# A change to a kernel

A Trainium2 kernel in raw Bass. Each change is traced through the code before it is run; then its result is given, and at the end why.

## The inputs

From the reference program:

~~~python
D_MODEL = 1024
BATCH = 1
SEQ = 256
DEPTH = 2
HEAD_DIM = 64
A_WIDTH = D_MODEL // 2
A_HEADS = A_WIDTH // HEAD_DIM
CHUNK = 128
B_WIDTH = D_MODEL // 2
CONV_WIDTH = 31
IN_WIDTH = 2 * A_WIDTH + 2 * B_WIDTH
ATTN_HEADS = D_MODEL // HEAD_DIM
DILATED_PATTERNS = ((128, 1), (512, 4), (2048, 16))
BLOCK = 128
ROPE_THETA = 10000.0
D_FF = 2816
FFN_CONV_WIDTH = 3
EPS = 1e-6
NEG = -1e30
DEPTH_2 = 1
N_BRANCH = 3
BRANCH_WIDTH = 512
SSM_HEADS = 8
SSM_HEAD_DIM = 64
SSM_INNER = 512
SSM_GROUPS = 2
SSM_STATE = 128
SSM_CONV = 4
SSD_CHUNK = 128
SSM_XBC = SSM_INNER + 2 * SSM_GROUPS * SSM_STATE
SB_HEADS = 4
SB_HEAD_DIM = 128
SB_INNER = 512
SB_BLOCK = 128
GDN_HEADS = 4
GDN_HEAD_DIM = 128
GDN_INNER = 512
GDN_CONV = 4
GDN_CHUNK = 64
MOE_GROUPS = 4
EXPERTS_PER_GROUP = 8
N_EXPERTS = 32
MOE_TOP_K = 2
EXPERT_FF = 512
MOE_BLOCK = 128
IN_SPLITS = (SSM_INNER, SSM_XBC, SSM_HEADS, 3 * SB_INNER, 3 * GDN_INNER, GDN_HEADS, GDN_HEADS, GDN_INNER, N_BRANCH * D_MODEL)
def setup_inputs(seed=0):
    out = dict(first_inputs(seed))
    for name, value in second_inputs(seed + 1).items():
        if name != "x":
            out[name + "_2"] = value
    return out
def setup_inputs(seed=0):
    import zlib
    import numpy as np
    out = dict(_drawn_inputs(seed))
    spreads = {}
    factors = {'even_b_in': 2.859,
     'even_v_ln_g': 6.631,
     'even_v_ln_b': 7.511,
     'even_b_s': 4.526,
     'even_conv_ln_g': 4.176,
     'even_conv_ln_b': 5.17,
     'odd_norm_g': 6.122,
     'ffn_norm_g': 2.906,
     'ffn_conv_b': 2.672,
     'norm_mix_2': 7.35,
     'norm_ffn_2': 6.083,
     'ssm_conv_b_2': 32.589,
     'ssm_d_2': 64.0,
     'ssm_norm_2': 29.573,
     'sb_q_norm_2': 8.0,
     'sb_k_norm_2': 8.0,
     'gdn_norm_2': 8.0,
     'b_group_2': 64.0,
     'b_router_2': 8.0}
    for name, (base, spread) in spreads.items():
        noise = np.random.default_rng([zlib.crc32(name.encode()), seed]).standard_normal(out[name].shape)
        drawn = base * np.exp(spread * noise) if base else spread * noise
        out[name] = jnp.asarray(drawn.astype(out[name].dtype))
    for name, factor in factors.items():
        out[name] = (out[name] * factor).astype(out[name].dtype)
    return out
~~~

## The kernel

This version passes the check below. Parts that the changes do not touch are left out, as marked.

~~~python
from contextlib import ExitStack
import numpy as np
import concourse.bass as bass
from concourse import mybir
F32 = mybir.dt.float32
F32R = mybir.dt.float32r
I32 = mybir.dt.int32
ALU = mybir.AluOpType
ACT = mybir.ActivationFunctionType
AX = mybir.AxisListType.X
ds = bass.ds
P = 128
T = 256
NT = T // P
D = 1024
KD = D // P
HALF = 512
KH = HALF // P
CONV = 31
FF = 2816
KF = FF // P
HEADS = 16
HD = 64
EPS = 1e-6
NEG = -1e30
RING = 4
ADA = 24
ARING = 3
E = 32
EG = 4
# ... lines 31 to 34 left out
LN_PANELS = 16
OUT0 = LN_PANELS
QKV1 = OUT0 + KD + 3 * KF
OUT1 = QKV1 + 3 * KD
BLOCK2 = OUT1 + KD + 3 * KF
PANELS = BLOCK2 + 40 + 36 + KD
def is_split(n):
    return OUT0 <= n < BLOCK2
# ... lines 43 to 50 stand in the diff
             ("ffn_cb", 2 * 44), ("final_norm", 8), ("c", 8), ("b_ada", 48), ("norm_mix", 8), ("norm_ffn", 8),
             ("ssm_cw", 32), ("ssm_cb", 8), ("ssm_norm", 4), ("ssm_d", 4), ("sb_qn", 1), ("sb_kn", 1),
             ("gdn_cw", 48), ("gdn_norm", 1)]
    at, out = 0, {}
# ... lines 55 to 58 left out
def const_arrays():
# ... lines 60 to 90 left out
    for n in range(6):
        b = 1 << n
        low = (j // (2 * b) == t // (2 * b)) & (j // b % 2 == 1) & (t // b % 2 == 0)
        if n == 0:
# ... lines 95 to 103 stand in the diff
    def __call__(self, sem, k=1):
        self.n[sem.name] = self.n.get(sem.name, 0) + k
        return self.now(sem)
    def now(self, sem):
        return self.n.get(sem.name, 0)
class Arena:
    def __init__(self, tensor, size):
        self.t, self.at, self.size = tensor, 0, size
    def take(self, n):
        self.at += n
        assert self.at <= self.size, self.at
        return self.t[:, self.at - n:self.at]
def program(nc, A, out):
    cols, ncols = col_layout()
    consts = const_arrays()
    ctx = ExitStack()
    with ctx:
        def sb(name, shape, dt=F32):
            return ctx.enter_context(nc.sbuf_tensor(name, shape, dt))
        def sem(name):
            return ctx.enter_context(nc.semaphore(name))
        x = sb("x", [P, KD, T])
        h = sb("h", [P, KD, T])
        sq = sb("sq", [P, KD, T])
        rs = sb("rs", [P, 4, T])
        cat = sb("cat", [P, KD, T])
        ring = sb("ring", [P, RING, D])
        colp = sb("colp", [P, ncols])
        nconst = sum(v.shape[1] for v in consts.values())
        cst = sb("cst", [P, nconst])
        rows = sb("rows", [P, NROWS])
# ... lines 135 to 139 left out
        K, at = {}, 0
        for name, v in consts.items():
            K[name] = cst[:, at:at + v.shape[1]]
            at += v.shape[1]
# ... lines 144 to 152 stand in the diff
            aring = sb1("aring", [P, ARING, 2 * D])
# ... lines 154 to 160 stand in the diff
            sgf = sb1("sgf", [P, 2, T])
        arena_t = sb("arena", [P, ARENA])
        lin = [ctx.enter_context(nc.psum_tensor(f"lin{b}", [P, 512], F32)) for b in range(4)]
        stat = ctx.enter_context(nc.psum_tensor("stat", [P, 4, T], F32))
        mixp = ctx.enter_context(nc.psum_tensor("mixp", [P, 4, T], F32))
        consts_loaded = sem("consts_loaded")
        extra_loaded = sem("extra_loaded")
        panel_loaded = [sem(f"panel_loaded{b}") for b in range(RING)]
        panel_done = sem("panel_done")
        w_hi_ready = sem("w_hi_ready")
        w_split = sem("w_split")
        w_split_pool = sem("w_split_pool")
        r_split = sem("r_split")
        bank_free = [sem(f"bank_free{b}") for b in range(4)]
        sq_ready = sem("sq_ready")
        sums_ready = sem("sums_ready")
        ln_done = sem("ln_done")
        rs_ready = sem("rs_ready")
        mean_ready = sem("mean_ready")
        centred = sem("centred")
        h_ready = sem("h_ready")
        dve_step = sem("dve_step")
        act_step = sem("act_step")
        tap0_done = sem("tap0_done")
# ... lines 185 to 190 stand in the diff
        mixed_ready = sem("mixed_ready")
        ya_ready = sem("ya_ready")
        yb_normed = sem("yb_normed")
        yb_ready = sem("yb_ready")
# ... lines 195 to 211 left out
        mod_read = sem("mod_read")
# ... lines 213 to 245 left out
        S2.at = mark
# ... lines 247 to 271 left out
        class Panels:
            def __init__(self, eng):
                self.eng, self.n, self.free = eng, 0, [0] * 4
            def done(self, j=0, it=None, per=RING):
                self.eng.wait_ge(panel_done, self.n + j + 1 if it is None else it * per + (self.n + j + 1))
                return (self.n + j) % RING
            def taken(self, j, it=None, per=1):
                b = (self.n + j) % RING
                v = self.free[b] + j // RING + 1
                self.eng.wait_ge(bank_free[b], v if it is None else it * per + v)
            def advance(self, k):
                for _ in range(k):
                    self.free[self.n % RING] += 1
                    self.n += 1
            def advance_down(self):
                self.n += KF
                self.free = [f + 1 for f in self.free]
            def settled(self):
# ... lines 290 to 299 stand in the diff
        v0 = a.take(KH * T).rearrange("p (k t) -> p k t", k=KH)
        sg0 = a.take(KH * T).rearrange("p (k t) -> p k t", k=KH)
        hc0 = a.take(KH * (T + PADC)).rearrange("p (k t) -> p k t", k=KH)
        cv0 = a.take(KH * T).rearrange("p (k t) -> p k t", k=KH)
        xc0 = a.take(KH * T).rearrange("p (k t) -> p k t", k=KH)
# ... lines 305 to 310 stand in the diff
        rc1 = a.take(2 * T).rearrange("p (k t) -> p k t", k=2)
        v1 = a.take(8 * T).rearrange("p (k t) -> p k t", k=8)
        vt1 = a.take(NT * D).rearrange("p (c f) -> p c f", c=NT)
        SC = 3 * P
        s1 = a.take(4 * SC).rearrange("p (b s) -> p b s", b=4)
# ... lines 316 to 321 left out
        def statbank(n):
            return stat[:, 2 * (n % 2):2 * (n % 2) + 2, :].rearrange("p a t -> p (a t)")
        def mixbank(n):
            return mixp[:, 2 * (n % 2):2 * (n % 2) + 2, :].rearrange("p a t -> p (a t)")
# ... lines 326 to 328 left out
        def _(sp):
            seen = Seen()
            n_panels = [0]
            panels_seen = Panels(sp)
            def load_panel(j=None, it=None, per=RING):
# ... lines 334 to 341 left out
                if it is None:
                    src = A["panels"][n, :, :]
                else:
                    src = A["panels"][ds(it * per + n, 1), :, :].rearrange("o p k -> p (o k)")
# ... lines 346 to 348 left out
            def load_panels(count):
                for _ in range(count):
                    load_panel()
            def load_loop(count):
                with sp.Fori(0, count // RING) as it:
                    for j in range(RING):
                        load_panel(j, it)
                n_panels[0] += count
            sp.dma_start(x[:, :, :], A["x"]).then_inc(consts_loaded, 16)
            early = 2 + P
            sp.dma_start(cst[:, 0:early], A["consts"][:, 0:early]).then_inc(consts_loaded, 16)
            sp.dma_start(colp[:, :], A["cols"]).then_inc(consts_loaded, 16)
            def load_ada(count):
                for a in range(n_ada[0], n_ada[0] + count):
                    if a >= ARING:
                        sp.wait_ge(ada_done, a - ARING + 1)
                    sp.dma_start(aring[:, a % ARING, :], A["ada"][a, :, :]).then_inc(ada_loaded[a % ARING], 16)
                n_ada[0] += count
            n_ada = [0]
            load_panels(4)
# ... lines 369 to 388 stand in the diff
            load_ada(5)
            load_panels(KD - 4)
            load_ffn()
            load_panels(PANELS - BLOCK2)
            panels_seen.advance(LN_PANELS + KD + 2 * KF)
# ... lines 394 to 399 left out
            def load_expert(e, s, before=None):
                if before is not None:
                    sp.wait_ge(M["C"], before)
                for part, dst in ((0, e_wg), (1, e_wu)):
                    sp.dma_start(dst[:, s, :, :].rearrange("p k f -> p (k f)"),
                                 A["experts"][e, part, :, :].rearrange("e p f -> p (e f)")).then_inc(M[f"gu_loaded{s}"], 16)
                if before is not None:
                    sp.wait_ge(M["E"], before)
# ... lines 408 to 426 left out
        def _(pe):
            seen = Seen()
# ... lines 429 to 463 left out
            def linear(rhs, count, k=KD, first=False):
                for m in range(count):
                    b = split_panel() if rhs is None else panel()
                    bank(b)
                    if rhs is None:
                        split_linear(b, first and m == 0)
                    else:
                        product(b, rhs, k, first and m == 0)
                    panels.advance(1)
# ... lines 473 to 489 left out
            def sums(src, groups, k):
                pe.wait_ge(sq_ready, seen(sq_ready))
                if seen.now(ln_done):
                    pe.wait_ge(ln_done, seen.now(ln_done))
                for g in range(groups):
                    for i in range(k):
                        mm = pe.matmul(stat[:, g, :], K["ones"], src[:, g * k + i, :], start=i == 0, stop=i == k - 1,
# ... lines 497 to 511 stand in the diff
                        bank(b, it)
                        split_linear(b)
# ... lines 514 to 519 stand in the diff
                        mm = split_matmul(downbank(m // 2)[:, (m % 2) * T:(m % 2 + 1) * T], (b, slice(m * P, (m + 1) * P)),
                                          parts, first and m % 2 == 0, last)
                    mm.then_inc(panel_done, 1)
                for k in (0, 1):
                    pe.wait_ge(act_tile, base + k + 1)
                    down(split_panel(k), slice(k, k + 1), k == 0, False)
                with pe.Fori(0, 4) as it:
                    for j in range(4):
                        pe.wait_ge(act_tile, it * 4 + (base + j + 3))
                        down(split_panel(j + 2, it), ds(it * 4 + (j + 2), 1), False, False)
                for k in range(18, KF):
                    pe.wait_ge(act_tile, base + k + 1)
                    down(split_panel(k), slice(k, k + 1), False, k == KF - 1)
                panels.advance_down()
                for b in range(4):
                    stream_sum([2 * b, 2 * b + 1])
            def modulation(bank, first, count):
                for a in range(first, first + count):
                    k = a % KD
                    pe.wait_ge(ada_loaded[a % ARING], 16 * (a // ARING + 1))
                    for q in range(4):
                        mm = pe.matmul(bank[32 * q:32 * q + 32, :], c_act[:, k:k + 1].to_broadcast([P, 32]),
                                       aring[:, a % ARING, q * 512:(q + 1) * 512], start=k == 0, stop=k == KD - 1,
                                       skip_group_check=True)
                    mm.then_inc(ada_done, 1)
            def modulation_columns(bank, chunk):
                pe.wait_ge(modrow_ready, chunk + 1)
                for i in range(4):
                    mm = pe.matmul(bank[:, 4 * i:4 * i + 4], modrow[:, i * P:(i + 1) * P], K["ident"][:, 0:P:32],
                                   start=True, stop=True, skip_group_check=True)
                mm.then_inc(mod_turned, 1)
            seen(act_tile, 2)
# ... lines 552 to 574 stand in the diff
                    mm = pe.matmul(mixp[64 * (hh % 2):64 * (hh % 2) + 64, hh // 2, c * P:(c + 1) * P],
# ... lines 576 to 590 stand in the diff
                if n >= 2:
                    pe.wait_ge(qk_ready, n - 1)
                pe.matmul(stat[:, 2 * (n % 2), :], K["swap"], qs1[:, n % 2, :], start=True, stop=True)\
# ... lines 594 to 643 left out
            modulation_columns(lin[2], 2)
            pe.wait_ge(mod_read, 3)
            project(None)
# ... lines 647 to 653 stand in the diff
                        pe.wait_ge(h_ready, seen(h_ready))
                    mm = pe.matmul(mixbank(0)[:, c * 16:(c + 1) * 16], h[:, i, c * P:(c + 1) * P], wsmall[:, i, 0:16],
                                   start=i == 0, stop=i == KD - 1, skip_group_check=True)
            mm.then_inc(ev("small_ready"), 1)
            linear(h, 8)
# ... lines 659 to 957 left out
        def _(act):
            seen = Seen()
            panels = Panels(act)
            def norm(src, tiles, groups=1, width=D):
                act.activation(sq[:, 0:tiles, :], src, ACT.Square).then_inc(sq_ready, 1)
                norm_rest(groups, width)
            next_split = [OUT0]
            def split_hi(upto):
                for n in range(next_split[0], upto):
                    next_split[0] = n + 1
                    if is_split(n):
                        act.wait_ge(panel_loaded[n % RING], 16 * (n // RING + 1))
                        act.wait_ge(panel_done, n - RING + 1)
                        act.activation(w_hi[:, n % RING, :], ring[:, n % RING, :], ACT.Copy).then_inc(w_hi_ready, 1)
            def split_hi_loop(n, it):
                act.wait_ge(panel_loaded[n % RING], it * 16 + 16 * (n // RING + 1))
                act.wait_ge(panel_done, it * RING + (n - RING + 1))
                act.activation(w_hi[:, n % RING, :], ring[:, n % RING, :], ACT.Copy).then_inc(w_hi_ready, 1)
            def stream_norm(first=False, down=False):
                for m in range(0, KD, 2 if down else 1):
                    if down:
                        act.wait_ge(bank_free[m // 2], panels.free[m // 2] + 1)
# ... lines 980 to 982 left out
                    act.activation(sq[:, m:m + n, :], x[:, m:m + n, :], ACT.Square).then_inc(sq_ready, 1)
                    if not (first or down):
                        split_hi(min(panels.n + m + 5, panels.n + KD + 2))
                if down:
                    panels.advance_down()
                elif not first:
                    panels.advance(KD)
# ... lines 990 to 1001 stand in the diff
                panels.advance(1)
                if panels.n > OUT0:
# ... lines 1004 to 1010 stand in the diff
                with act.Fori(0, KF // 2) as it:
                    for j in range(4):
                        if j % 2 == 0:
                            act.wait_ge(act_tile, it * 2 + (1 + l * KF + j // 2))
                        b = panels.done(j, it)
                        tile = j // 2 + KF * (j % 2)
                        tap0(ub[:, j, :], b, colp[:, ds(it * 2 + (w2 + tile), 1)], colp[:, ds(it * 2 + (cb + tile), 1)])
                        if j % 2 == 1:
                            panels.taken(j - 1, it)
                            act.activation(sgf[:, j // 2, :], ub[:, j - 1, :], ACT.Silu).then_inc(silu_done, 1)
                        split_hi_loop(panels.n + j + RING, it)
                panels.advance(2 * KF)
                for n in range(4, 6):
                    split_hi_loop(panels.n + n, 0)
                with act.Fori(0, 4) as it:
                    for j in range(4):
                        split_hi_loop(panels.n + 6 + j, it)
                next_split[0] = panels.n + KF
                split_hi(min(panels.n + KF + 2, BLOCK2))
            act.wait_ge(consts_loaded, 48)
            stream_norm(first=True)
            act.activation(c_act[:, :], col("c", 0, KD), ACT.Silu).then_inc(silu_done, 1)
            for j in range(4):
                take(sg0[:, j, :], ACT.Sigmoid, bias=col("b_in", 12 + j))
# ... lines 1035 to 1059 stand in the diff
                    act.wait_ge(qk_ready, n - 1)
                take(qs1[:, n % 2, :])
            for n in range(8):
                take(v1[:, n, :])
            for i in range(HEADS + 2):
                if i < HEADS:
# ... lines 1066 to 1068 left out
                    for c, (a0, a1) in enumerate(((0, P), (P, 3 * P))):
                        ins = act.activation(p1[:, i % 4, a0:a1], s1[:, i % 4, a0:a1], ACT.Exp,
                                             bias=mx1[:, 2 * i + c:2 * i + c + 1], accum_out=l1[:, 2 * i + c:2 * i + c + 1])
                    ins.then_inc(exp_ready, 1)
                if i >= 2:
# ... lines 1074 to 1077 left out
                    act.activation(pt1[:, g % 4, :], statbank(g)[:, 0:SC], ACT.Copy).then_inc(pt_copied, 1)
# ... lines 1079 to 1084 left out
            def step(ins):
                ins.then_inc(act_step, 1)
                act.wait_ge(act_step, seen(act_step))
# ... lines 1088 to 1097 left out
            for m in range(KD):
                act.wait_ge(ev("x_final"), m + 1)
                act.activation(sq[:, m, :], x[:, m, :], ACT.Square).then_inc(sq_ready, 1)
            norm_rest(1, D)
            def shifted(half):
                for k in range(KD):
                    act.wait_ge(ev("h_scaled"), half * KD + k + 1)
                    act.activation(h[:, k, :], h[:, k, :], ACT.Identity, bias=mod[:, 3 * half * KD + k:3 * half * KD + k + 1])\
# ... lines 1106 to 1112 stand in the diff
            step(act.activation(spe, spe, ACT.Exp, scale=-1.0))
            act.activation(spl, spe, ACT.Ln, bias=K["one"]).then_inc(ev("small_act"), 1)
            conv_tiles(xb, 8, lambda n: col("ssm_cw", 24 + n), lambda n: col("ssm_cb", n), ev("xb_ready"))
            act.wait_ge(ev("cums_copied"), 1)
            act.activation(mdec, mdif, ACT.Exp)
            act.activation(kdec, gdif, ACT.Exp)
            act.activation(eg, cums[:, :, 8:12], ACT.Exp).then_inc(ev("decays_ready"), 1)
# ... lines 1120 to 1122 left out
            def gates(i, first, last):
                if i != BRANCHES[0] and first == 0:
                    act.wait_ge(gated, 8 * BRANCHES.index(i))
                for j in range(first, last):
                    if j % 3:
                        b = panels.done()
                        act.activation(gates8[:, 2 * (j // 3) + j % 3 - 1, :], lin[b][:, 0:T], ACT.Tanh, scale=0.5)\
                            .then_inc(bank_free[b], 1)
# ... lines 1131 to 1195 left out
            act.activation(r_e2, r_e2, ACT.Exp).then_inc(ev("top_exp"), 1)
            act.wait_ge(M["B"], 1)
            act.activation(e_hgT_flat, statbank(1), ACT.Copy).then_inc(M["hgT"], 1)
            def moe_step(it, s):
                act.wait_ge(M["C"], it * 2 + (s + 1))
                act.wait_ge(M["hid"], it * 2 + (s + 1))
                act.activation(e_sg, mixbank(0)[:, 0:T], ACT.Silu).then_inc(M["silu"], 1)
                act.wait_ge(M["B"], it * 2 + (s + 2))
                act.activation(e_hgT_flat, statbank(1), ACT.Copy).then_inc(M["hgT"], 1)
                act.wait_ge(M["E"], it * 2 + (s + 1))
                act.activation(e_yb, statbank(1), ACT.Copy).then_inc(M["yb"], 1)
# ... lines 1207 to 1211 left out
            with act.If(more == 1):
                with act.Fori(E // 2, NE // 2) as it:
                    moe_step(it, 0)
# ... lines 1215 to 1221 stand in the diff
                                   ALU.subtract).then_inc(w_split_pool, 1)
        @block.vector
        def _(dve):
            seen = Seen()
            panels = Panels(dve)
            def link(ins):
                ins.then_inc(dve_step, 1)
                dve.wait_ge(dve_step, seen(dve_step))
            next_split = [OUT0]
            def split_lo(upto):
                for n in range(next_split[0], upto):
                    next_split[0] = n + 1
# ... lines 1234 to 1240 stand in the diff
                dve.tensor_tensor(w_lo[:, n % RING, :], ring[:, n % RING, :], w_hi[:, n % RING, :].bitcast(F32), ALU.subtract)\
                    .then_inc(w_split, 1)
            def split_stream(gain):
                dve.wait_ge(rs_ready, seen(rs_ready))
                at = {}
                for k in range(KD + 2):
# ... lines 1247 to 1250 left out
                    if 1 <= k <= KD:
                        dve.wait_ge(dve_step, at["whole", k - 1])
                        dve.tensor_copy(r_hi[:, k - 1, :], h[:, k - 1, :]).then_inc(dve_step, 1)
                        at["hi", k - 1] = seen(dve_step)
                    if k >= 2:
                        dve.wait_ge(dve_step, at["hi", k - 2])
                        dve.tensor_tensor(r_lo[:, k - 2, :], h[:, k - 2, :], r_hi[:, k - 2, :].bitcast(F32), ALU.subtract)\
                            .then_inc(h_ready, 1)
            def split_rows(tiles, src):
                link(dve.tensor_copy(r_hi[:, tiles, :], src))
                return dve.tensor_tensor(r_lo[:, tiles, :], src, r_hi[:, tiles, :].bitcast(F32), ALU.subtract)
# ... lines 1262 to 1276 left out
            def ffn(l):
# ... lines 1278 to 1280 left out
                first = cols["ffn_cw"][0] + l * 3 * 2 * KF
                base = seen.now(dve_step)
                taps = l * 2 * KF
# ... lines 1284 to 1292 left out
                with dve.Fori(0, KF // 2) as it:
                    step = base
                    for j in range(4):
# ... lines 1296 to 1298 left out
                        dve.scalar_tensor_tensor(ub[:, j, 1:T], lin[b][:, 0:T - 1], colp[:, ds(it * 2 + (tile + 2 * KF), 1)],
                                                 ub[:, j, 1:T], ALU.mult, ALU.add).then_inc(dve_step, 1)
# ... lines 1301 to 1307 left out
                        dve.scalar_tensor_tensor(ub[:, j, 2:T], lin[b][:, 0:T - 2], colp[:, ds(it * 2 + tile, 1)],
                                                 ub[:, j, 2:T], ALU.mult, ALU.add).then_inc(bank_free[b], 1)
                        if j == 2:
                            hidden_lo(it, 0, step)
                        if j % 2 == 1:
                            dve.wait_ge(silu_done, it * 2 + (1 + l * KF + j // 2 + 1))
                            panels.taken(j, it)
                            dve.tensor_tensor(sgf[:, j // 2, :], sgf[:, j // 2, :], ub[:, j, :], ALU.mult).then_inc(dve_step, 1)
                            step += 1
                    split_lo_loop(panels.n + 3 + RING, it)
                    hidden_hi(it, 1, step)
# ... lines 1319 to 1324 stand in the diff
                    for j in range(4):
                        split_lo_loop(panels.n + 6 + j, it)
                next_split[0] = panels.n + KF
                split_lo(min(panels.n + KF + 2, BLOCK2))
                dve.wait_ge(panel_done, panels.n + KF)
                for b in range(4):
# ... lines 1331 to 1341 stand in the diff
                                                                            col("b_ada", 16 * chunk, 16)))
                dve.tensor_tensor(out, bank[:, 0:16].rearrange("p (i j) -> p i j", i=4), bias, ALU.add).then_inc(mod_read, 1)
            for half in range(2):
                dve.memset(hc0[:, 2 * half:2 * half + 2, 0:PADC], 0.0).then_inc(act_tile, 1)
# ... lines 1346 to 1405 stand in the diff
            split_stream(lambda k: col("odd_norm", k))
            split_lo(panels.n + 4)
            for n in range(16):
                panels.taken(0)
                panels.advance(1)
# ... lines 1411 to 1413 left out
                dve.tensor_tensor(qk1[:, n, :], rc1[:, 0, :], rc1[:, 1, :], ALU.add).then_inc(qk_ready, 1)
# ... lines 1415 to 1423 left out
            bias = cst[:, bias_at:bias_at + SC]
# ... lines 1425 to 1718 left out
            groups, experts = r_lg[:, :, 0:EG], r_lg[:, :, EG:EG + E]
            first_max(r_goh, groups, r_best, EG)
            dve.tensor_tensor(r_ge, groups, wide(r_best, EG), ALU.subtract).then_inc(ev("route_in"), 1)
            for c in range(NT):
                v = experts[:, c, :].rearrange("p (g e) -> p g e", g=EG)
                dst = r_ml[:, c, :].rearrange("p (g e) -> p g e", g=EG)
# ... lines 1725 to 1727 left out
            for c in range(NT):
                dst = r_ml[:, c, :].rearrange("p (g e) -> p g e", g=EG)
# ... lines 1730 to 1800 left out
def kernel(**inputs):
# ... lines 1802 to 1805 left out
    def tiles(v):
# ... lines 1807 to 1820 left out
    def ffn(l):
        up = columns(g["ffn_w_up"][l]).reshape(2, KF, P, D).transpose(1, 0, 2, 3).reshape(2 * KF, P, D)
        return [up, g["ffn_w_down"][l].reshape(KF, P, D)]
    even, w_in = columns(g["even_w_in"][0]), g["w_in_2"][0]
    ada = _np.ascontiguousarray(g["w_ada_2"][0].reshape(KD, P, 3, 2 * D).transpose(2, 0, 1, 3).reshape(ADA, P, 2 * D))
# ... lines 1826 to 1829 left out
    for first, end in ((XBC0, DT0), (Z0, XBC0), (GQ0, GAB0), (SB0, GQ0), (GG0, BR0)):
# ... lines 1831 to 1834 left out
        stream.append(_np.concatenate([branch, pairs], axis=1).reshape(12, P, D))
    stream.append(columns(g["w_out_2"][0]))
    panels = _np.ascontiguousarray(_np.concatenate(stream, axis=0))
    experts = _np.ascontiguousarray(_np.stack([
        g["w_gate_2"][0].reshape(E, KD, P, HALF).transpose(0, 2, 1, 3).reshape(E, P, KD * HALF),
        g["w_up_2"][0].reshape(E, KD, P, HALF).transpose(0, 2, 1, 3).reshape(E, P, KD * HALF),
        g["w_down_2"][0].reshape(E, KH, P, D).transpose(0, 2, 1, 3).reshape(E, P, KH * D)], axis=1))
    layout, _ = col_layout()
    arrays = {
        "cols": _np.ascontiguousarray(_np.concatenate([tiles(source[k]) for k in layout], axis=1)),
# ... lines 1845 to 1856 stand in the diff
    aps = {k: nc.dram_tensor(f"in_{k}", v.shape, _mybir.dt.float32, kind="ExternalInput").ap() for k, v in arrays.items()}
    out = nc.dram_tensor("out_x", (P, KD, T), _mybir.dt.float32, kind="ExternalOutput").ap()
# ... lines 1859 to 1862 left out
~~~

## The check

Each version is built for the chip and then run in the instruction-level simulator with its race detector on. The run must end, and the outputs must be finite and agree with the reference within bounds. A version can fail by a data race, a semaphore race, a deadlock, NaN or inf, wrong values, a read of memory that it has not written, or a refusal by the build. The simulator fills memory that was never written with NaN and refuses most reads of bytes that still belong to an earlier tile. The race detector takes semaphore waits and drains, with what follows from them, as order. Queue order serves between TensorE's matmuls and transposes, except in the row-tile case below; on another engine it does not order a compute instruction's write after an earlier compute instruction's read, whatever the distance. It also counts as data races, when nothing orders them, two engines on one PSUM bank and 32-partition quadrant, reads included; two matmuls from different row tiles of one tiling mode into one bank and quadrant; and two Pool instructions in which different Q7 cores both read or both write the same 16 partitions, the cores being counted from each operand's start partition. A wait on an engine's compute instruction covers its earlier compute instructions. Most reads of SBUF or PSUM bytes last written under another tensor's name are refused, padding included.

## Change 1, to the kernel above

~~~diff
--- before.py
+++ after.py
@@ -43,8 +43,10 @@
 def splits_before(n):
     return sum(is_split(m) for m in range(n))
 POOL_SLOT = 3
-def lower_parts(n, slots):
-    return sum(is_split(m) and m % RING in slots for m in range(n))
+def on_pool(n):
+    return n % RING == POOL_SLOT or OUT0 <= n < OUT0 + RING
+def lower_parts(n, pool):
+    return sum(is_split(m) and on_pool(m) == pool for m in range(n))
 def col_layout():
     sizes = [("even_norm", 8), ("b_in", 16), ("vln_g", 4), ("vln_b", 4), ("conv_w", CONV * 4), ("conv_b", 4),
              ("cln_g", 4), ("cln_b", 4), ("odd_norm", 8), ("ffn_norm", 16), ("ffn_cw", 2 * 3 * 44),
@@ -95,9 +97,8 @@
             out["low0"] = low
         out[f"lowT{n}"] = low.T
     return {k: np.ascontiguousarray(v, dtype=np.float32) for k, v in out.items()}
-ROWS = {"b_s": (0, 1024), "b_route": (1024, 36), "dt_bias": (1060, 8), "gdn_dt_bias": (1068, 4),
-        "a_log": (1072, 8), "gdn_a_log": (1080, 4)}
-NROWS = 1084
+ROWS = {"b_route": (0, 36), "dt_bias": (36, 8), "gdn_dt_bias": (44, 4), "a_log": (48, 8), "gdn_a_log": (56, 4)}
+NROWS = 60
 class Seen:
     def __init__(self):
         self.n = {}
@@ -144,9 +145,6 @@
         def col(name, i=0, n=1):
             a = cols[name][0] + i
             return colp[:, a:a + n]
-        def row(name):
-            a, m = ROWS[name]
-            return rows[:, a:a + m]
         with ExitStack() as first_block:
             def sb1(name, shape, dt=F32, stack=first_block):
                 return stack.enter_context(nc.sbuf_tensor(name, shape, dt))
@@ -154,7 +152,7 @@
             w_hi, w_lo = sb1("w_hi", [P, RING, D], F32R), sb1("w_lo", [P, RING, D], F32R)
             r_hi, r_lo = sb1("r_hi", [P, KD, T], F32R), sb1("r_lo", [P, KD, T], F32R)
             with ExitStack() as mixers:
-                MIXERS = 14016
+                MIXERS = 14528
                 mixers_t = sb1("mixers", [P, MIXERS], stack=mixers)
             hid_hi, hid_lo = sb1("hid_hi", [P, KF, T], F32R), sb1("hid_lo", [P, KF, T], F32R)
             ub = sb1("ub", [P, 4, T])
@@ -185,6 +183,7 @@
         silu_done = sem("silu_done")
         act_tile = sem("act_tile")
         conv_step = sem("conv_step")
+        v_scaled = sem("v_scaled")
         v_normed = sem("v_normed")
         vt_ready = sem("vt_ready")
         vt_copied = sem("vt_copied")
@@ -290,10 +289,9 @@
                 for b in range(4):
                     self.eng.wait_ge(bank_free[b], self.free[b])
         def wait_split(eng, n, it=None):
-            slots = (POOL_SLOT,) if n % RING == POOL_SLOT else [s for s in range(RING) if s != POOL_SLOT]
-            event = w_split_pool if n % RING == POOL_SLOT else w_split
-            v = lower_parts(n, slots) + 1
-            eng.wait_ge(event, v if it is None else it * len(slots) + v)
+            event = w_split_pool if on_pool(n) else w_split
+            v = lower_parts(n, on_pool(n)) + 1
+            eng.wait_ge(event, v if it is None else it * (1 if on_pool(n) else RING - 1) + v)
         a = Arena(mixers_t, MIXERS)
         PADC = CONV - 1
         u0 = a.take(KH * T).rearrange("p (k t) -> p k t", k=KH)
@@ -305,6 +303,7 @@
         vt0 = a.take(NT * HALF).rearrange("p (c f) -> p c f", c=NT)
         ws0 = a.take(8 * P).rearrange("p (h t) -> p h t", h=8)
         wsm0 = a.take(8 * P).rearrange("p (h t) -> p h t", h=8)
+        bs0 = a.take(4 * P).rearrange("p (j t) -> p j t", j=4)
         a = Arena(mixers_t, MIXERS)
         qk1 = a.take(16 * T).rearrange("p (k t) -> p k t", k=16)
         qs1 = a.take(2 * T).rearrange("p (k t) -> p k t", k=2)
@@ -369,20 +368,25 @@
             sp.dma_start(cst[:, early:], A["consts"][:, early:]).then_inc(extra_loaded, 16)
             sp.dma_start(rows[:, :], A["rows"].partition_broadcast(P)).then_inc(extra_loaded, 16)
             sp.dma_start(ws0[:, :, :], A["even_w_s"]).then_inc(extra_loaded, 16)
+            sp.dma_start(bs0[:, :, :], A["b_s"]).then_inc(extra_loaded, 16)
             sp.dma_start(wsmall[:, :, :], A["w_small"]).then_inc(extra_loaded, 16)
-            for _ in range(LN_PANELS // 2 - 2):
+            for _ in range(4):
                 load_ada(1)
                 load_panels(2)
-            load_ada(2)
             load_panels(4)
-            load_ada(8)
+            load_ada(3)
+            load_panels(4)
+            load_ada(4)
             load_panels(KD - 4)
-            def load_ffn():
-                load_loop(2 * KF)
+            load_ada(3)
+            def load_ffn(ada=0):
+                load_panels(4)
+                load_ada(ada)
+                load_loop(2 * KF - 4)
                 load_panels(2)
                 load_loop(16)
                 load_panels(4)
-            load_ffn()
+            load_ffn(2)
             load_ada(3)
             load_panels(3 * KD)
             load_panels(4)
@@ -497,15 +501,17 @@
                                        skip_group_check=True)
                 mm.then_inc(sums_ready, 1)
                 seen(ln_done)
-            def mean(src, n):
+            def mean(src, dst):
                 for i in range(KH):
-                    mm = pe.matmul(mixp[:, 2 * n, :], K["mean512"], src[:, i, :], start=i == 0, stop=i == KH - 1)
+                    mm = pe.matmul(dst, K["mean512"], src[:, i, :], start=i == 0, stop=i == KH - 1)
                 mm.then_inc(mean_ready, 1)
-            def ffn():
+            def ffn(chunk=None):
                 for j in range(4):
                     b = split_panel(j)
                     bank(b)
                     split_linear(b, first=j == 0)
+                if chunk is not None:
+                    modulation_columns(mixbank(1), chunk)
                 with pe.Fori(1, KF // 2) as it:
                     for j in range(4):
                         b = split_panel(j, it)
@@ -514,6 +520,8 @@
                 panels.advance(2 * KF)
                 base = seen.now(act_tile)
                 seen(act_tile, KF)
+                if chunk is not None:
+                    pe.wait_ge(mod_read, chunk + 1)
                 def down(b, k, first, last):
                     parts = [t[:, k, :].rearrange("p k t -> p (k t)") for t in (hid_hi, hid_lo)]
                     for m in range(KD):
@@ -552,23 +560,33 @@
             pe.wait_ge(consts_loaded, 48)
             for m in range(KD):
                 stream_sum([m])
-            for pair in range(8):
+            for pair in range(4):
                 linear(h, 2, first=pair == 0)
                 if pair == 0:
                     pe.wait_ge(silu_done, seen(silu_done))
                 modulation(statbank(1), pair, 1)
+            linear(h, 4)
+            v_taken = list(panels.free)
+            linear(h, 1)
+            for b in range(4):
+                pe.wait_ge(bank_free[b], v_taken[b])
+            pe.wait_ge(extra_loaded, 80)
+            mean(v0, mixp[:, 0, :])
+            linear(h, 1)
+            sums(sq, 1, KH)
+            linear(h, 2)
+            modulation(statbank(1), 4, 1)
             panels.settled()
-            pe.wait_ge(extra_loaded, 64)
-            mean(v0, 0)
-            modulation_columns(statbank(1), 0)
-            modulation(lin[1], 8, 4)
-            sums(sq, 1, KH)
-            pe.wait_ge(v_normed, 1)
-            for c in range(NT):
-                for j in range(KH):
+            pe.wait_ge(conv_step, CONV * KH)
+            mean(cv0, lin[3][:, 0:T])
+            for j in range(KH):
+                pe.wait_ge(v_normed, j + 1)
+                for c in range(NT):
                     mm = pe.transpose(mixbank(c)[:, j * P:(j + 1) * P], v0[:, j, c * P:(c + 1) * P], K["ident"])
-                mm.then_inc(vt_ready, 1)
-            modulation(lin[1], 12, 4)
+                    if j == KH - 1:
+                        mm.then_inc(vt_ready, 1)
+            modulation(statbank(1), 5, 1)
+            sums(sq[:, KH:2 * KH, :], 1, KH)
             pe.wait_ge(vt_copied, 2)
             for hh in range(8):
                 for c in range(NT):
@@ -576,15 +594,14 @@
                                    vt0[:, c, hh * HD:(hh + 1) * HD], wsm0[:, hh, :], start=True, stop=True,
                                    skip_group_check=True)
             mm.then_inc(mixed_ready, 1)
-            modulation_columns(lin[1], 1)
-            pe.wait_ge(conv_step, CONV * KH)
+            modulation(statbank(1), 6, 2)
             pe.wait_ge(ya_ready, 1)
-            mean(cv0, 1)
-            sums(sq, 1, KH)
+            modulation(mixbank(1), 8, 3)
             pe.wait_ge(r_split, 1 + KH)
-            pe.wait_ge(mod_read, 2)
             project(None)
-            ffn()
+            modulation(mixbank(1), 11, 5)
+            modulation_columns(statbank(1), 0)
+            ffn(1)
             def swap_halves(n):
                 b = (qk_first + n) % 4
                 pe.wait_ge(bank_free[b], panels.free[b])
@@ -647,7 +664,7 @@
             ffn()
             for m in range(KD):
                 stream_sum([m])
-            pe.wait_ge(extra_loaded, 64)
+            pe.wait_ge(extra_loaded, 80)
             for c in range(NT):
                 for i in range(KD):
                     if c == 0:
@@ -990,12 +1007,12 @@
                 norm_rest(1, D)
                 if not first:
                     split_hi(panels.n + 4)
-            def norm_rest(groups, width):
+            def norm_rest(groups, width, at=0):
                 act.wait_ge(sums_ready, seen(sums_ready))
-                act.activation(rs[:, 0:groups, :], stat[:, 0:groups, :], ACT.Ln, bias=K["eps"], scale=1.0 / width)\
+                act.activation(rs[:, at:at + groups, :], stat[:, 0:groups, :], ACT.Ln, bias=K["eps"], scale=1.0 / width)\
                     .then_inc(ln_done, 1)
                 act.wait_ge(ln_done, seen(ln_done))
-                act.activation(rs[:, 0:groups, :], rs[:, 0:groups, :], ACT.Exp, scale=-0.5).then_inc(rs_ready, 1)
+                act.activation(rs[:, at:at + groups, :], rs[:, at:at + groups, :], ACT.Exp, scale=-0.5).then_inc(rs_ready, 1)
             def take(dst, func=ACT.Copy, **kw):
                 b = panels.done()
                 act.activation(dst, lin[b][:, 0:T], func, **kw).then_inc(bank_free[b], 1)
@@ -1004,7 +1021,9 @@
                     split_hi(panels.n + RING)
             def tap0(dst, b, w, bias):
                 act.activation(dst, lin[b][:, 0:T], ACT.Identity, bias=bias, scale=w).then_inc(tap0_done, 1)
-            def ffn(l):
+            def ffn(l, first=None):
+                if first is not None:
+                    first()
                 w2 = cols["ffn_cw"][0] + (l * 3 + 2) * 2 * KF
                 cb = cols["ffn_cb"][0] + l * 2 * KF
                 act.activation(sgf[:, 0, 0:1], K["one"], ACT.Silu)
@@ -1035,25 +1054,39 @@
                 panels.advance(1)
             for j in range(4):
                 take(v0[:, j, :], ACT.Gelu_apprx_tanh, bias=col("b_in", 4 + j))
-            for j in range(4):
+            def gelu_u(j):
                 take(u0[:, j, :], ACT.Gelu_apprx_tanh, bias=col("b_in", j))
             def modulation_row(bank, chunk):
                 act.wait_ge(ada_done, 8 * (chunk + 1))
                 if chunk:
                     act.wait_ge(mod_turned, chunk)
                 act.activation(modrow[:, :], bank, ACT.Copy).then_inc(modrow_ready, 1)
-            modulation_row(statbank(1), 0)
-            act.wait_ge(centred, 1)
-            norm(xc0, KH, width=HALF)
+            def squares(k, n):
+                act.wait_ge(centred, n)
+                act.activation(sq[:, k:k + KH, :], (xc0, sg0)[n - 1], ACT.Square).then_inc(sq_ready, 1)
+            gelu_u(0)
+            squares(0, 1)
+            gelu_u(1)
+            norm_rest(1, HALF)
+            gelu_u(2)
+            split_hi(OUT0 + 2)
+            gelu_u(3)
+            for j in range(KH):
+                act.wait_ge(v_scaled, j + 1)
+                act.activation(v0[:, j, :], v0[:, j, :], ACT.Identity, bias=col("vln_b", j)).then_inc(v_normed, 1)
+            squares(KH, 2)
+            norm_rest(1, HALF, 1)
             split_hi(OUT0 + 4)
-            modulation_row(lin[1][:, :], 1)
-            act.wait_ge(centred, 2)
-            norm(xc0, KH, width=HALF)
+            act.wait_ge(ya_ready, 1)
+            act.activation(r_hi[:, 0:KH, :], cat[:, 0:KH, :], ACT.Copy).then_inc(yb_ready, 1)
             act.wait_ge(yb_normed, 1)
             for j in range(KH):
-                act.activation(cat[:, KH + j, :], cv0[:, j, :], ACT.Silu, bias=col("cln_b", j)).then_inc(yb_ready, 1)
+                act.activation(cat[:, KH + j, :], cv0[:, j, :], ACT.Silu, bias=col("cln_b", j)).then_inc(act_step, 1)
+                act.wait_ge(act_step, seen(act_step))
+                act.activation(r_hi[:, KH + j, :], cat[:, KH + j, :], ACT.Copy).then_inc(yb_ready, 1)
+            modulation_row(statbank(1), 0)
             stream_norm()
-            ffn(0)
+            ffn(0, lambda: modulation_row(mixbank(1), 1))
             stream_norm(down=True)
             for n in range(16):
                 if n >= 2:
@@ -1106,7 +1139,7 @@
                         .then_inc(h_ready, 1)
             shifted(0)
             act.wait_ge(ev("small_in"), 1)
-            act.wait_ge(extra_loaded, 64)
+            act.wait_ge(extra_loaded, 80)
             act.activation(ea, rows[:, ROWS["a_log"][0]:ROWS["a_log"][0] + 12], ACT.Exp)
             act.activation(beta_in, beta_in, ACT.Exp, scale=-1.0)
             step(act.activation(spe, spin, ACT.Abs))
@@ -1215,7 +1248,11 @@
                     moe_step(it, 1)
         @block.gpsimd
         def _(pool):
-            first = OUT0 + (POOL_SLOT - OUT0) % RING
+            for n in range(OUT0, OUT0 + RING):
+                pool.wait_ge(w_hi_ready, splits_before(n) + 1)
+                pool.tensor_tensor(w_lo[:, n % RING, :], ring[:, n % RING, :], w_hi[:, n % RING, :].bitcast(F32),
+                                   ALU.subtract).then_inc(w_split_pool, 1)
+            first = OUT0 + RING + (POOL_SLOT - OUT0) % RING
             with pool.Fori(0, (BLOCK2 - first + RING - 1) // RING) as it:
                 pool.wait_ge(w_hi_ready, it * RING + (splits_before(first) + 1))
                 pool.tensor_tensor(w_lo[:, POOL_SLOT, :], ring[:, POOL_SLOT, :], w_hi[:, POOL_SLOT, :].bitcast(F32),
@@ -1234,7 +1271,7 @@
                     if is_split(n):
                         split_lo_loop(n)
             def split_lo_loop(n, it=None):
-                if n % RING == POOL_SLOT:
+                if on_pool(n):
                     return
                 v = splits_before(n) + 1
                 dve.wait_ge(w_hi_ready, v if it is None else it * RING + v)
@@ -1319,6 +1356,9 @@
                     hidden_lo(it, 1, step + 1)
                 seen(dve_step, 4 * KF)
                 panels.advance(2 * KF)
+                if l == 0:
+                    modulations(statbank(1), 0)
+                    modulations(mixbank(1), 1)
                 for n in range(4, 6):
                     split_lo_loop(panels.n + n)
                 with dve.Fori(0, 4) as it:
@@ -1331,11 +1371,6 @@
                     dve.tensor_tensor(x[:, 2 * b:2 * b + 2, :], x[:, 2 * b:2 * b + 2, :],
                                       downbank(b).rearrange("p (m t) -> p m t", m=2), ALU.add).then_inc(bank_free[b], 1)
                 panels.advance_down()
-            def centre(src, n):
-                dve.wait_ge(mean_ready, n + 1)
-                dve.tensor_tensor(xc0, src, mixp[:, 2 * n:2 * n + 1, :].broadcast_to([P, KH, T]), ALU.subtract)\
-                    .then_inc(centred, 1)
-                dve.wait_ge(centred, n + 1)
             def modulations(bank, chunk):
                 dve.wait_ge(mod_turned, chunk + 1)
                 out, bias = (ap.rearrange("p (j i) -> p i j", j=4) for ap in (mod[:, 16 * chunk:16 * chunk + 16],
@@ -1346,60 +1381,70 @@
             dve.wait_ge(act_tile, 2)
             dve.wait_ge(consts_loaded, 48)
             scale_stream(lambda k: col("even_norm", k), h_ready)
-            for j in range(KH):
+            taps, last = [0] * KH, [0] * KH
+            def gate_tile(j):
                 panels.taken(0)
                 b = panels.done(1)
                 dve.scalar_tensor_tensor(hc0[:, j, PADC:], lin[b][:, 0:T], col("b_in", 8 + j), sg0[:, j, :], ALU.add, ALU.mult)\
                     .then_inc(bank_free[b], 1)
                 panels.advance(2)
-            panels.advance(8)
-            for b in (1, 3):
-                dve.wait_ge(bank_free[b], 2)
-            for j in range(KH):
-                dve.tensor_scalar(cv0[:, j, :], hc0[:, j, 0:T], col("conv_w", j), col("conv_b", j), ALU.mult, ALU.add)\
-                    .then_inc(conv_step, 1)
-            with dve.Fori(1, CONV) as tap:
-                for j in range(KH):
-                    dve.wait_ge(conv_step, tap * KH + (j - 3))
-                    dve.scalar_tensor_tensor(cv0[:, j, :], hc0[:, j, ds(tap, T)], colp[:, ds(tap * KH + (cols["conv_w"][0] + j), 1)],
-                                             cv0[:, j, :], ALU.mult, ALU.add).then_inc(conv_step, 1)
-            dve.wait_ge(extra_loaded, 64)
+                dve.wait_ge(bank_free[b], panels.free[b])
+            def convolve(tiles, rounds):
+                for _ in range(rounds):
+                    for j in tiles:
+                        tap, w = taps[j], col("conv_w", taps[j] * KH + j)
+                        if tap == 0:
+                            ins = dve.tensor_scalar(cv0[:, j, :], hc0[:, j, 0:T], w, col("conv_b", j), ALU.mult, ALU.add)
+                        else:
+                            dve.wait_ge(conv_step, last[j])
+                            ins = dve.scalar_tensor_tensor(cv0[:, j, :], hc0[:, j, tap:tap + T], w, cv0[:, j, :], ALU.mult, ALU.add)
+                        ins.then_inc(conv_step, 1)
+                        taps[j], last[j] = tap + 1, seen(conv_step)
+            def centre(dst, src, mean, n):
+                dve.wait_ge(mean_ready, n)
+                dve.tensor_tensor(dst, src, mean.unsqueeze(1).broadcast_to([P, KH, T]), ALU.subtract).then_inc(centred, 1)
+                dve.wait_ge(centred, n)
+            gate_tile(0)
+            convolve((0,), 16)
+            dve.wait_ge(extra_loaded, 80)
             link(dve.tensor_tensor(wsm0, ws0, K["upto"].unsqueeze(1).broadcast_to([P, 8, P]), ALU.mult))
+            gate_tile(1)
+            convolve((0, 1), 9)
+            gate_tile(2)
+            convolve((0, 1, 2), 6)
+            gate_tile(3)
+            convolve((1, 2, 3), 16)
+            panels.advance(4)
             panels.settled()
-            centre(v0, 0)
+            centre(xc0, v0, mixp[:, 0, :], 1)
+            convolve((2, 3), 9)
+            convolve((3,), 6)
+            panels.advance(4)
             dve.wait_ge(rs_ready, seen(rs_ready))
             for j in range(KH):
-                ins = dve.scalar_tensor_tensor(v0[:, j, :], xc0[:, j, :], col("vln_g", j), rs[:, 0, :], ALU.mult, ALU.mult)
-            link(ins)
-            for j in range(KH):
-                ins = dve.tensor_scalar(v0[:, j, :], v0[:, j, :], col("vln_b", j), None, ALU.add)
-            ins.then_inc(v_normed, 1)
+                dve.scalar_tensor_tensor(v0[:, j, :], xc0[:, j, :], col("vln_g", j), rs[:, 0, :], ALU.mult, ALU.mult)\
+                    .then_inc(v_scaled, 1)
+            dve.wait_ge(conv_step, CONV * KH)
+            centre(sg0, cv0, lin[3][:, 0:T], 2)
             for c in range(NT):
                 dve.wait_ge(vt_ready, c + 1)
                 dve.tensor_copy(vt0[:, c, :], mixbank(c)).then_inc(vt_copied, 1)
-            split_lo(OUT0 + 4)
             dve.wait_ge(mixed_ready, 1)
-            bs = row("b_s").rearrange("p (j two t) -> p j two t", two=2, t=P)
-            for half in range(2):
-                for c in range(NT):
-                    o = 64 * half
-                    ins = dve.tensor_tensor(xc0[o:o + 64, :, c * P:(c + 1) * P], mixp[o:o + 64, :, c * P:(c + 1) * P],
-                                            bs[o:o + 64, :, half, :], ALU.add)
+            panels.settled()
+            for c in range(NT):
+                s = slice(c * P, (c + 1) * P)
+                ins = dve.tensor_tensor(xc0[:, :, s], mixp[:, :, s], bs0, ALU.add)
             link(ins)
             dve.tensor_tensor(cat[:, 0:KH, :], xc0, u0, ALU.mult).then_inc(ya_ready, 1)
-            dve.wait_ge(ya_ready, 1)
-            split_rows(slice(0, KH), cat[:, 0:KH, :]).then_inc(r_split, 1)
-            modulations(statbank(1), 0)
-            modulations(lin[1], 1)
-            dve.wait_ge(conv_step, CONV * KH)
-            centre(cv0, 1)
             dve.wait_ge(rs_ready, seen(rs_ready))
             for j in range(KH):
-                ins = dve.scalar_tensor_tensor(cv0[:, j, :], xc0[:, j, :], col("cln_g", j), rs[:, 0, :], ALU.mult, ALU.mult)
+                ins = dve.scalar_tensor_tensor(cv0[:, j, :], sg0[:, j, :], col("cln_g", j), rs[:, 1, :], ALU.mult, ALU.mult)
             ins.then_inc(yb_normed, 1)
-            for j in range(KH):
+            for j in range(1 + KH):
+                tiles = slice(0, KH) if j == 0 else slice(KH + j - 1, KH + j)
                 dve.wait_ge(yb_ready, j + 1)
-                split_rows(slice(KH + j, KH + j + 1), cat[:, KH + j:KH + j + 1, :]).then_inc(r_split, 1)
+                dve.tensor_tensor(r_lo[:, tiles, :], cat[:, tiles, :], r_hi[:, tiles, :].bitcast(F32), ALU.subtract)\
+                    .then_inc(r_split, 1)
             residual(8)
             ffn(0)
             panels.settled()
@@ -1845,12 +1890,13 @@
         "x": _np.ascontiguousarray(g["x"][0].T.reshape(KD, P, T).transpose(1, 0, 2)),
         "consts": _np.concatenate(list(const_arrays().values()), axis=1),
         "rows": _np.concatenate([v.reshape(-1) for v in (
-            g["even_b_s"], g["b_group_2"], g["b_router_2"], g["ssm_dt_bias_2"], g["gdn_dt_bias_2"], g["ssm_a_log_2"],
+            g["b_group_2"], g["b_router_2"], g["ssm_dt_bias_2"], g["gdn_dt_bias_2"], g["ssm_a_log_2"],
             g["gdn_a_log_2"])]),
         "even_w_s": _np.ascontiguousarray(g["even_w_s"][0].transpose(2, 0, 1)),
         "w_small": _np.ascontiguousarray(_np.concatenate(
             [g["w_in_2"][0][:, DT0:DT0 + 8], g["w_in_2"][0][:, GAB0:GAB0 + 8], g["w_group_2"][0], g["w_router_2"][0]],
             axis=1).reshape(KD, P, 52).transpose(1, 0, 2)),
+        "b_s": _np.ascontiguousarray(_np.repeat(g["even_b_s"][0].reshape(4, 2, 1, P), HD, axis=2).reshape(4, P, P).transpose(1, 0, 2)),
         "panels": panels, "ada": ada, "experts": experts,
     }
     nc = _bacc.Bacc("TRN2", target_bir_lowering=False, num_devices=1)
~~~

### Trace

1. Hunks in order.
 - `on_pool`, `lower_parts`: panels 16..19 all count as Pool panels.
 - `ROWS`, `NROWS`: `b_s` leaves, 1084 to 60; `row()` removed.
 - `MIXERS` 14016 to 14528; new semaphore `v_scaled`; `wait_split` uses `on_pool`; new `bs0`.
 - SP: one more extra DMA (`bs0`); `ada` and panel loads reordered.
 - PE: `mean(src, dst)`; modulation chunk 1 moves from `lin[1]` to `mixbank(1)`; `ffn(chunk)`; the first mixer is interleaved with the u panels; `extra_loaded` 80.
 - ACT: `norm_rest(at)`, `ffn(first)`, `squares`, bias add on `v0`, `r_hi` copies, `modulation_row` moved.
 - Pool: subtractions for 16..19, then a loop from a new `first`.
 - DVE: `split_lo_loop` skips `on_pool`; convolution unrolled; `centre` takes dst and mean; modulations move into `ffn(0)`; one-pass `bs0` add; `r_lo` from ACT's `r_hi`.
 - Host: `b_s` array, rows without it.

2. Split counts. OUT0=16, QKV1=90, OUT1=114, BLOCK2=188. Pool does 16,17,18,19, then `first = 16+4+(3-16)%4 = 23`, with (188-23+3)//4 = 42 trips: 23..187. Its first loop wait is `splits_before(23)+1` = 8, which is panel 23's copy. PE at 27: `lower_parts(27,True)` counts 16..19 and 23, so it waits for 6, Pool's sixth increment. At 24: non-pool 20,21,22, so it waits for 4; strides 1 and 3 per trip hold. DVE's `next_split` starts at 16 and returns on 16..19, so `w_split` counts only 20 onward. Pool's write of slot 3 for 23 follows `w_hi_ready`, which ACT raises after `panel_done, n - RING + 1`, so PE has read the old slot. Counts agree.

3. SP order against PE. ada0..3 go between panels 4..11, then 12..15; ada4,5,6 need `ada_done` 2,3,4, met by the four pairs. Panels 16..19 follow; ada7..10 need 5..8, given by modulations 4,5,6,7. Modulation 7 needs ada7, which needs only 5 and panels up to 19 (all sixteen linears are done by then). Panels 20..23 need panels 16..19 split; ada11,12,13 need 9,10,11, given by `modulation(mixbank(1), 8, 3)` before `project`. Panels 24..27 come before ada14,15 (12,13). ACT's `split_hi` reaches 27 at most before the FFN, so it never needs a panel behind ada14. Total 4+3+4+3+2 = 16, and the following `load_ada(3)` starts at 16. `load_loop(2 * KF - 4)` makes 10 trips from n=28. No cycle here.

4. Can the interleaving of ACT, PE and DVE lock? PE runs panel 12, then waits `v_taken` = 3 per bank: ACT's v takes. `mean` raises `mean_ready` 1. Panel 13 uses bank 1, free by its third release. `sums` needs `sq_ready` from `squares(0, 1)`, which follows `gelu_u(0)` (panel 12) and `centred` 1. DVE reaches that centre after finite convolution work and `extra_loaded`. ACT then takes panel 13, does `norm_rest`, takes 14, and `split_hi(18)` needs `panel_done` 13 and 14, both past. PE runs 14 and 15 without needing ACT beyond v takes. The chain goes forward.

5. `extra_loaded` 80: late consts, rows, ws0, bs0, wsmall are five DMAs, 5×16. Every shown consumer waits for the full total (a smaller count names no particular DMA). `load_panels(4)` before them needs no release.

6. Convolution. Tile 0: 16+9+6=31; tile 1: 9+6+16=31; tile 2: 6+16+9=31; tile 3: 16+9+6=31. Total 124 = CONV*KH. Each tap waits its own tile's last count; tap 30 reads `hc0` columns 30..285 of 286. `gate_tile` waits its own `bank_free[b]`, so `hc0` has landed before tap 0; for j=3 that is bank 3 at 2. The pads were waited by `act_tile` 2. Closed by `dve.wait_ge(conv_step, last[j])`.

7. Does in-place reuse race? `centre(sg0, cv0, lin[3]...)` overwrites `sg0` after its gate reads, each waited via `bank_free`. `v0` scaling overwrites what PE's mean and DVE's centre read, waited by `mean_ready` and `centred`. The later `xc0` write follows DVE's own scaling reads: `v_scaled` goes to ACT, `v_normed` to PE, `vt_ready` back to DVE. ACT's read of `xc0` is behind `sq_ready`, `sums_ready` and `rs_ready`. `cv0`'s final write follows `centred` 2 and `mean_ready` 2. `rs[:, 1]` is separate from `rs[:, 0]`, whose next writer follows `v_scaled`. These accesses are ordered.

8. PSUM banks. `mixp[:, 0]` is read by centre 1 before any transpose, which waits `v_normed`. At `vt_ready` 1 DVE reads mix bank 0 while PE's remaining transpose is in bank 1. Mixing waits `vt_copied, 2`. `mixbank(1)` modulation starts after `ya_ready`, issued after both `mixp` reads were linked. `mean(cv0, lin[3])` follows `panels.settled()`; panel 19's write of lin[3] follows `ya_ready`, behind DVE's read. `statbank(1)` accumulates beside `stat[:, 0]`, a different 2 KiB bank, so `first_mm` of the sums cannot clear it by the PSUM page's zero-region rule.

9. Chunk 1 accumulates over `project`. Does `project` or `stream_sum` touch mix bank 1? Those bodies are left out; `norm_rest` reads `stat[:, 0:groups]`, and printed linears use `lin`, so nothing printed does. The column write into `statbank(1)` waits `modrow_ready` 1, raised by ACT before `stream_norm`. ACT's row 1 waits `ada_done` 16 and `mod_turned` 1; PE's `modulation_columns(mixbank(1), 1)` waits row 2. DVE reads both after the up loop, and `pe.wait_ge(mod_read, chunk + 1)` holds the down matmuls until 2. Each of these waits leads back only to earlier instructions; no lock.

10. `r_hi` / `r_lo`. ACT copies tiles 0..3 after `ya_ready`, then Silu into `cat[4+j]`, waits `act_step`, copies. `yb_ready` reaches 5; DVE's slices are 0:4, 4:5 .. 7:8; `r_split` reaches 5 = 1+KH. Each wait on ACT covers the earlier `cat` write. DVE reads ACT's F32R copy through `bitcast(F32)`, as already done for `w_hi`.

11. Data and space. `b_s`: (4,2,1,128) repeated to (4,2,64,128), reshaped (4,128,128), transposed to [p, j, t]: partition half selects head 2j or 2j+1, as the removed code did. Rows concatenate 36,8,4,8,4 = 60, matching `ROWS`. `bs0` ends at 5120+1144+1024+2048+512 = 9848 of 14528. Mixers grow 2048 bytes, rows shrink 4096. `bs0` overlies later hidden tiles, but its only read is linked before `ffn`. Whether a left-out line still calls `row()` cannot be seen.

12. Operand legality. The new DVE adds and subtracts have one PSUM input each; Pool's operands are all SBUF, starting at partition 0, in separate slots. ACT's `Identity` with a column bias is an existing form.

13. No fault follows from the printed lines. The riskiest access is chunk 1's long-lived accumulation in `mixbank(1)`, closed at its start by `pe.wait_ge(ya_ready, 1)` and at its end by `pe.wait_ge(mod_read, chunk + 1)`. The remaining doubt lies in the left-out bodies of `project` and `stream_sum`. The forecast is a pass.

Verdict before the run: it passes the check (chance of passing: 83 in 100).

### Result

The version passed the check. It also gave the right result on a Trainium2 chip.

## Why change 1 passed

A near version deadlocked:

~~~text
DeadlockException: Deadlock detected!
simulate(): machine quiescent with 10 timeline(s) still parked — deadlock:
  Core 0: ACT waits for SP, SP waits for PE, PE waits for ACT.
  The program has branches, so an instruction said to be still to come may never run.
  Core 0: ACT is stuck at I-5527 (EventSemaphore, just before kernel.py:986): panel_loaded0 (Sem102) is 64 and must be >= 80. SP I-104 (DMACopy, kernel.py:345) would add 16, but comes 1 instruction after I-102, where SP is stuck; 37 more instructions would add to it.
[cut]
~~~

From that version to this one:

~~~diff
--- before.py
+++ after.py
@@ -375,15 +375,17 @@
                 load_panels(2)
             load_panels(4)
-            load_ada(5)
+            load_ada(3)
             load_panels(4)
-            load_ada(2)
+            load_ada(4)
             load_panels(KD - 4)
-            load_ada(5)
-            def load_ffn():
-                load_loop(2 * KF)
+            load_ada(3)
+            def load_ffn(ada=0):
+                load_panels(4)
+                load_ada(ada)
+                load_loop(2 * KF - 4)
                 load_panels(2)
                 load_loop(16)
                 load_panels(4)
-            load_ffn()
+            load_ffn(2)
             load_ada(3)
             load_panels(3 * KD)
~~~

The near version broke in SP's order of `ada` and panel loads. `load_ada` waits for `ada_done` at `a - ARING + 1`, so ada7 needs 5 and ada8 needs 6. The sixth increment comes from `modulation(statbank(1), 5, 1)`, which PE issues after `panels.settled()` and after the transposes behind `pe.wait_ge(v_normed, j + 1)`. ACT runs `gelu_u(3)`, whose release of bank 3 `settled()` needs, and raises `v_normed`, only after `split_hi(OUT0 + 2)`, which needs panels 16 and 17 loaded. Panels 16 and 17 must therefore go out before ada8.

Here `load_ada(3)` sends ada4..6 (`ada_done` 2, 3, 4), `load_panels(4)` sends panels 16..19, and only then does `load_ada(4)` send ada7..10. The rule comes from the code: SP issues its stream in order.

The near version's `load_ada(5)` put ada4..8 ahead of panel 16. Its message fits: `panel_loaded0` is 64 (panels 0, 4, 8, 12) and must reach 80, which is panel 16; ACT waits for SP, SP for PE, PE for ACT. By the printed order SP is at ada8's wait, since modulation 4 gives the 5 that ada7 needs, and PE is at `panels.settled()`, which comes before its `v_normed` waits and needs `gelu_u(3)`'s release of bank 3; the message names neither wait.

The later moves, including panels 24..27 ahead of ada14 and ada15, were not run apart from this one.

The trace in hindsight. The forecast was right. Step 3 decided it: ada4..6 before panels 16..19, then ada7..10 needing 5..8. The counts recompute correctly. It did not say that modulation 5 sits behind `panels.settled()` and `v_normed`, and step 4 checked `split_hi(18)` against `panel_done` 13 and 14 but not against `panel_loaded`, the very wait that hung the near version. Two sentences are too broad, without effect on the verdict. Step 4 says that PE runs 14 and 15 without needing ACT beyond the v takes, but `sums(sq, 1, KH)` comes before them and waits for ACT's `sq_ready`, as that step itself says. Step 12 gives each new DVE subtraction one PSUM input, but the `r_lo` subtraction reads only SBUF. Step 9 rested on the left-out bodies of `project` and `stream_sum`, and step 11 on possible left-out calls of `row()`; the pass settles both for this program.

To carry over. When loads for two consumers share one in-order issue stream and are reordered, trace each load's wait through to the instruction that satisfies it, and check that nothing on that path needs a load placed later in the same stream.
